# A change to a kernel

A Trainium2 kernel in Tile. Each change is traced through the code before it is run; then its result is given, and at the end why.

## The inputs

From the reference program:

~~~python
D_MODEL = 1024
BATCH = 1
SEQ = 1024
DEPTH = 1
A_HEADS = 4
A_QK_DIM = 64
A_V_DIM = 2 * A_QK_DIM
A_WIDTH = A_HEADS * A_V_DIM
B_PAIRS = ((128, 1), (512, 4), (2048, 16))
B_GROUPS = len(B_PAIRS)
B_HEADS = 4
B_HEAD_DIM = 128
B_WIDTH = B_HEADS * B_HEAD_DIM
B_BLOCK = 128
Q_BLOCK = 128
A_Q_COLS = A_HEADS * 2 * A_QK_DIM
A_K_COLS = A_HEADS * 2 * A_QK_DIM
A_V_COLS = A_HEADS * A_V_DIM
B_COLS = B_GROUPS * B_WIDTH
GATE_COLS = 2 * D_MODEL
IN_COLS = A_Q_COLS + A_K_COLS + A_V_COLS + 3 * B_COLS + GATE_COLS
D_FF = 2816
CONV_WIDTH = 3
ROPE_THETA = 10000.0
NORM_EPS = 1e-6
kernel_name = "hybrid_diffattn_dilated_convglu"
_drawn_inputs = setup_inputs
def setup_inputs(seed: int = 0) -> dict:
    key = jax.random.key(seed)
    ks = jax.random.split(key, 20)
    f32 = jnp.float32
    def nrm(k, shape, scale):
        return jax.random.normal(k, shape, f32) * scale
    def gain(k, shape):
        return 1.0 + 0.05 * jax.random.normal(k, shape, f32)
    x = jax.random.normal(ks[0], (BATCH, SEQ, D_MODEL), f32)
    offset = jax.random.randint(ks[1], (BATCH, 1), 0, 1024, dtype=jnp.int32)
    positions = (offset + jnp.arange(SEQ, dtype=jnp.int32)[None, :]).astype(jnp.int32)
    return {
        "x": x,
        "positions": positions,
        "pre_mix_g": gain(ks[2], (DEPTH, D_MODEL)),
        "w_in": nrm(ks[3], (DEPTH, D_MODEL, IN_COLS), D_MODEL ** -0.5),
        "diff_lambda": nrm(ks[4], (DEPTH, 4, A_QK_DIM), 0.1),
        "diff_head_g": gain(ks[5], (DEPTH, A_V_DIM)),
        "w_a_out": nrm(ks[6], (DEPTH, A_WIDTH, D_MODEL), A_WIDTH ** -0.5),
        "w_b_out": nrm(ks[7], (DEPTH, B_WIDTH, D_MODEL), B_WIDTH ** -0.5),
        "w_mix_out": nrm(ks[8], (DEPTH, D_MODEL, D_MODEL), D_MODEL ** -0.5),
        "post_mix_g": gain(ks[9], (DEPTH, D_MODEL)),
        "pre_ffn_g": gain(ks[10], (DEPTH, D_MODEL)),
        "w_up": nrm(ks[11], (DEPTH, D_MODEL, 2 * D_FF), D_MODEL ** -0.5),
        "conv_w": nrm(ks[12], (DEPTH, CONV_WIDTH, 2 * D_FF), CONV_WIDTH ** -0.5),
        "conv_b": nrm(ks[13], (DEPTH, 2 * D_FF), 0.01),
        "w_down": nrm(ks[14], (DEPTH, D_FF, D_MODEL), D_FF ** -0.5),
        "post_ffn_g": gain(ks[15], (DEPTH, D_MODEL)),
    }
def setup_inputs(seed=0):
    import zlib
    import numpy as np
    out = dict(_drawn_inputs(seed))
    spreads = {}
    factors = {'diff_lambda': 23.854, 'conv_b': 6.946}
    for name, (base, spread) in spreads.items():
        noise = np.random.default_rng([zlib.crc32(name.encode()), seed]).standard_normal(out[name].shape)
        drawn = base * np.exp(spread * noise) if base else spread * noise
        out[name] = __import__('jax').numpy.asarray(drawn.astype(out[name].dtype))
    for name, factor in factors.items():
        out[name] = (out[name] * factor).astype(out[name].dtype)
    return out
~~~

## The kernel

This version passes the check below. Parts that the changes do not touch are left out, as marked.

~~~python
import functools
import itertools
import math
from contextlib import ExitStack
import numpy as np
import concourse.bacc as bacc
import concourse.bass as bass
import concourse.tile as tile
from concourse import mybir
from concourse._compat import with_exitstack
from concourse.bass_utils import run_bass_kernel_spmd
from concourse.masks import make_identity
F32 = mybir.dt.float32
F32R = mybir.dt.float32r
I32 = mybir.dt.int32
AF = mybir.ActivationFunctionType
ALU = mybir.AluOpType
AX = mybir.AxisListType
PSUM = bass.MemoryType.PSUM
DRAM = bass.MemoryType.DRAM
P = 128
S = 1024
D = 1024
KC = D // P
AH, QK = 4, 64
BG, BH = 3, 4
DIL = (1, 4, 8)
FF = 2816
NF = FF // P
EPS = 1e-6
THETA = 10000.0
LAM_INIT = 0.8 - 0.6 * math.exp(0.0)
MAGIC = 12582912.0
C1 = 6.28125
C2 = 0.00193023681640625
C3 = 2 * math.pi - C1 - C2
NEG = -1.0e30
FULL = 3
NH = NF // 2
AHEAD, T1_AT, LAST = 4, 5, 7
MIX_UNITS = {3: (0,), 4: (1,), 5: (2, 4), 6: (3, 5), 7: (6, 7)}
START_GATES, A_FILLS, B_GATES = 2, ("pggg", "pvgg", "wpgg", "PVg"), 3
SLOTS = 18
LEFT_PAD = 32
FIRST_GATES = (0, 1, 2)
RSQRT_MAGIC = float(0x5F3759DF)
QA, KA, VA, QB, KB, VB, GT = 0, 512, 1024, 1536, 3072, 4608, 6144
def plan():
    order = [("t", GT + i * P) for i in FIRST_GATES]
    for pair in range(2):
        for h in (2 * pair, 2 * pair + 1):
            order += [("t", QA + h * P), ("t", KA + h * P)]
            if h % 2 == 0:
                order += [("v", VA + pair * 256, i) for i in range(2)]
    for pair in range(2):
        for g in range(BG):
            order += [("v", VB + g * 512 + pair * 256, i) for i in range(2)]
            for h in (2 * pair, 2 * pair + 1):
                order += [("t", QB + g * 512 + h * P), ("t", KB + g * 512 + h * P)]
    order += [("t", GT + i * P) for i in range(2 * KC) if i not in FIRST_GATES]
    return order
class Joined:
    def __init__(self, tiles):
        self.tiles = tiles
    def __getitem__(self, at):
        rows, cols = at
        n = cols.start // 512
        return self.tiles[n][rows, cols.start - n * 512 : cols.stop - n * 512]
@with_exitstack
def trunk(ctx: ExitStack, tc: tile.TileContext, a, out):
    nc = tc.nc
    dma = nc.sync.dma_start
    def open_pool(stack, name, bufs=1, side="left", **kw):
        if "space" not in kw:
            kw.update(side=side, reuse_waits="tile")
        return stack.enter_context(tc.tile_pool(name=name, bufs=bufs, **kw))
    edge = open_pool(ctx, "edge", side="right").tile([P, 24], F32, name="edge")
    cols, gpre, rstd = (edge[:, i * 8 : (i + 1) * 8] for i in range(3))
    const = open_pool(ctx, "const")
    tiny = open_pool(ctx, "tiny", bufs=4)
    wpool = open_pool(ctx, "wpool")
    dram = open_pool(ctx, "dram", space=DRAM)
    acc = open_pool(ctx, "acc", bufs=3, space=PSUM)
    pt = open_pool(ctx, "pt", bufs=2, space=PSUM)
    def psum(dt=F32, pool=acc, tag="acc"):
        return pool.tile([P, 512], dt, tag=tag, name=tag)
    raws_in = []
    def slot_w(pool=None, bufs=6):
        return [(pool or wpool).tile([P, 512], F32R, tag=t, name=n, bufs=bufs) for t, n in (("wh", "whi"), ("wl", "wlo"))]
    def load_raw(src):
        raw = raws_in[-1].tile([P, 512], F32, tag="raw", name="raw")
        dma(raw, src)
        return raw
    def load_unit(src, pool=None, tag="w", bufs=3, scale=None):
        if pool:
            hi, lo = (pool.tile([P, 1024], F32R, tag=t, name=n, bufs=bufs) for t, n in zip(tag, ("whi", "wlo")))
        else:
            hi, lo = (Joined(t) for t in zip(*(slot_w() for _ in range(2))))
        for sl in halves():
            raw = load_raw(src[:, sl])
            if scale is None:
                split(hi[:, sl], lo[:, sl], raw)
            else:
                nc.scalar.activation(hi[:, sl], raw, AF.Copy, scale=scale)
                nc.vector.scalar_tensor_tensor(lo[:, sl], raw, scale, hi[:, sl].bitcast(F32), op0=ALU.mult, op1=ALU.subtract)
        return hi, lo
    def sub(eng, lo, src, hi):
        eng.tensor_tensor(lo, src, hi.bitcast(F32), op=ALU.subtract)
    def split(hi, lo, src, eng=None):
        nc.scalar.activation(hi, src, AF.Copy)
        sub(eng or nc.vector, lo, src, hi)
    def mm3(o, sh, sl, mh, ml, first, last):
        nc.tensor.matmul(o, sh, mh, start=first, stop=False)
        nc.tensor.matmul(o, sl, mh, start=False, stop=False)
        nc.tensor.matmul(o, sh, ml, start=False, stop=last)
    def rsqrt(ss, n, pool, tag, eps=EPS):
        width = ss.shape[-1]
        v, y, w = (pool.tile([P, width], F32, tag=tag + c, name=tag + c) for c in "vyw")
        if isinstance(eps, float):
            nc.vector.tensor_scalar(v, ss, 1.0 / n, eps, op0=ALU.mult, op1=ALU.add)
        else:
            nc.vector.scalar_tensor_tensor(v, ss, 1.0 / n, eps, op0=ALU.mult, op1=ALU.add)
        nc.vector.tensor_scalar(y.bitcast(I32), v.bitcast(I32), -0.5, RSQRT_MAGIC, op0=ALU.mult, op1=ALU.add)
        f = 1.0
        for _ in range(3):
            if width == 1:
                nc.vector.tensor_scalar(w, y, y, v, op0=ALU.mult, op1=ALU.mult)
                nc.vector.tensor_scalar(y, w, -3.0 * f * f, y, op0=ALU.add, op1=ALU.mult)
            else:
                nc.vector.tensor_tensor(w, y, y, op=ALU.mult)
                nc.vector.tensor_tensor(w, w, v, op=ALU.mult)
                nc.vector.scalar_tensor_tensor(y, w, -3.0 * f * f, y, op0=ALU.add, op1=ALU.mult)
            f = -2.0 * f * f * f
        nc.vector.tensor_scalar(y, y, 1.0 / f, None, op0=ALU.mult)
        return y
    def halves():
        return [slice(i * 512, (i + 1) * 512) for i in range(2)]
    ident = const.tile([P, P], F32, name="ident")
    make_identity(nc, ident)
    ones = const.tile([P, LEFT_PAD], F32, name="ones")
    nc.vector.memset(ones, 1.0)
    half_pi = cols[:, 1:2]
    dma(gpre, a["pre_mix_g"])
    ghead = const.tile([P, 1], F32, name="ghead")
    tab_d = dram.tile([3, P, S], F32, name="tab_d")
    oa_d = dram.tile([AH, P, S], F32, name="oa_d")
    ob_d = dram.tile([BH, P, S], F32, name="ob_d")
    og_d = dram.tile([BH, BG, P, S], F32, name="og_d")
    st_d = dram.tile([BH, BG, 2, S], F32, name="st_d")
    e_d = dram.tile([BH, BG, S], F32, name="e_d")
    v_d = dram.tile([4, S, 256], F32, name="v_d")
    gt_d = dram.tile([2 * KC, P, S], F32, name="gt_d")
    x2_d = dram.tile([S, D], F32, name="x2_d")
    c_d = dram.tile([NF, P, S], F32, name="c_d")
    w_in, order = a["w_in"], plan()
    where = {k: i for i, k in enumerate(order)}
    xs = ExitStack()
    xg = open_pool(xs, "xg")
    xh = xg.tile([P, KC, S], F32R, name="xh")
    xl = xg.tile([P, KC, S], F32R, name="xl")
    def proj_t(col, evacuate):
        wh, wl = load_unit(w_in[where[("t", col)]])
        for half, sl in enumerate(halves()):
            ps = psum()
            for k in range(KC):
                w = slice(k * P, (k + 1) * P)
                mm3(ps, wh[:, w], wl[:, w], xh[:, k, sl], xl[:, k, sl], k == 0, k == KC - 1)
                if k == KC - 1:
                    evacuate(half, sl, ps)
                if k % 2:
                    yield 0.5
    def put_gate(i, sl, ps):
        t = rt.tile([P, 512], F32, tag="t2", name="gate")
        nc.vector.tensor_tensor(t, ps, rstd_row[:, sl], op=ALU.mult)
        nc.scalar.dma_start(gt_d[i][:, sl], t)
    def gate(i):
        return proj_t(GT + i * P, lambda half, sl, ps: put_gate(i, sl, ps))
    due, clock = [], [0]
    def later(n, fn):
        due.append((clock[0] + n, fn))
        due.sort(key=lambda d: d[0])
    def jobs(todo, weight=lambda i: 1):
        for i, fn in enumerate(todo):
            with tc.high_priority(offset=30):
                fn()
            clock[0] += 1
            n = sum(t <= clock[0] for t, _ in due)
            yield weight(i) / (n + 1)
            for _ in range(n):
                with tc.high_priority(offset=30):
                    due.pop(0)[1]()
                yield weight(i) / (n + 1)
    def rest_due(weight):
        n = len(due)
        while due:
            with tc.high_priority(offset=30):
                due.pop(0)[1]()
            yield weight / n
    def interleave(steps, weight, *fills):
        size = sum(n for _, n in fills)
        fill = itertools.chain(*(f for f, _ in fills))
        done = past = 0
        for w in steps:
            past += w
            while done * weight < size * past:
                piece = next(fill, None)
                if piece is None:
                    break
                done += piece
        for _ in fill:
            pass
    attn = ExitStack()
    rt = open_pool(attn, "rt", side="right", bufs=2)
    raws_in.append(rt)
    ps_s = open_pool(attn, "ps_s", bufs=2, space=PSUM)
    ps_o = open_pool(attn, "ps_o", space=PSUM)
    tabs = open_pool(attn, "tabs", side="right")
    rstd_row = tabs.tile([P, S], F32, name="rstd_row")
    slots = open_pool(attn, "slots", side="right")
    st_a = ExitStack()
    def slot(name, shape=(P, S), dt=F32R):
        return slots.tile(list(shape), dt, tag="slot", name=name, bufs=SLOTS)
    def new_tabs():
        return [tabs.tile([P, S], F32, tag=t, name=t) for t in ("cos", "sin")]
    def tables(sin, cos, tmp):
        pos = tmp.tile([P, S], I32, tag="kk", name="pos")
        ang = tmp.tile([P, S], F32, tag="ang", name="ang")
        kk = tmp.tile([P, S], F32, tag="kk", name="kk")
        dma(pos, a["positions"].partition_broadcast(P))
        nc.vector.tensor_copy(ang, pos)
        nc.vector.tensor_scalar(ang, ang, cols[:, 0:1], None, op0=ALU.mult)
        for dst, off in ((sin, 0.0), (cos, 0.25)):
# ... lines 233 to 241 left out
    def load_tabs(first, n):
        cos, sin = new_tabs()
        for q in range(P // n):
            to = slice(q * n, (q + 1) * n)
            dma(cos[to], tab_d[0][first : first + n])
            dma(sin[to], tab_d[1 if q % 2 else 2][first : first + n])
        return cos, sin
    nlam = const.tile([P, 1], F32, name="nlam")
    with ExitStack() as st0:
        prep = open_pool(st0, "prep")
        ssx = prep.tile([P, 8], F32, name="ssx")
        raws = [prep.tile([P, 1024], F32, tag=f"raw{n}", name="raw") for n in range(len(FIRST_GATES))]
        first = [[Joined(t) for t in zip(*(slot_w() for _ in range(2)))] for _ in FIRST_GATES]
        xts = {}
        def load_first(c0, c1):
            for n, i in enumerate(FIRST_GATES):
                dma(raws[n][:, c0:c1], w_in[where[("t", GT + i * P)]][:, c0:c1])
        def split_first(c0, c1):
            for n in range(len(FIRST_GATES)):
                split(*(t[:, c0:c1] for t in first[n]), raws[n][:, c0:c1], nc.gpsimd if n == 1 else None)
        def load_x(k, parts=1):
            xts[k] = prep.tile([P, S], F32, tag="xt", name="xt", bufs=3)
            for n in range(parts):
                sl = slice(n * S // parts, (n + 1) * S // parts)
                dma(xts[k][:, sl], a["xT"][k][:, sl])
        def split_x(k, parts=1):
            for n in range(parts):
                sl = slice(n * S // parts, (n + 1) * S // parts)
                nc.scalar.activation(xh[:, k, sl], xts[k][:, sl], AF.Copy, scale=gpre[:, k : k + 1])
                nc.vector.scalar_tensor_tensor(xl[:, k, sl], xts[k][:, sl], gpre[:, k : k + 1], xh[:, k, sl].bitcast(F32),
                                               op0=ALU.mult, op1=ALU.subtract)
        zeros = prep.tile([P, 256], F32, tag="kk", name="zeros")
# ... lines 274 to 298 left out
        for n, i in enumerate(FIRST_GATES):
            t = prep.tile([P, S], F32, tag=f"raw{n}", name="gate")
# ... lines 301 to 303 left out
        for m in range(8):
            t = prep.tile([P, D], F32, tag="xt", name="xn", bufs=3)
            dma(t, a["x"][m * P : (m + 1) * P, :])
            sq = prep.tile([P, D], F32, tag="kk", name="sq")
# ... lines 308 to 312 left out
        tab = [prep.tile([P, S], F32, tag="xt", name=n, bufs=3) for n in ("sin", "cos")]
        tables(*tab, prep)
        neg = prep.tile([P, S], F32, tag="xt", name="neg", bufs=3)
# ... lines 316 to 323 left out
        for t, to in zip((tab[1], tab[0], neg), tab_d):
            dma(to, t)
        cos_a, sin_a = load_tabs(64, 32)
        lv = prep.tile([P, 4 * QK], F32, name="lv")
        dma(lv, a["diff_lambda"].partition_broadcast(P))
        lp = prep.tile([P, 2, QK], F32, name="lp")
        lv4 = lv.rearrange("p (a b d) -> p a b d", a=2, b=2)
        nc.vector.tensor_tensor(lp, lv4[:, :, 0, :], lv4[:, :, 1, :], op=ALU.mult)
        ls = prep.tile([P, 2], F32, name="ls")
        nc.vector.tensor_reduce(ls, lp, axis=AX.X, op=ALU.add)
        le = prep.tile([P, 2], F32, name="le")
# ... lines 335 to 337 left out
    def rotated(ps, cos, sin, sl, quarter):
        t1 = rt.tile([P, 512], F32, tag="t1", name="t1")
        t2 = rt.tile([P, 512], F32, tag="t2", name="t2")
        for q in range(P // quarter):
            src, dst = slice((q ^ 1) * quarter, ((q ^ 1) + 1) * quarter), slice(q * quarter, (q + 1) * quarter)
            nc.scalar.activation(t1[dst], ps[src], AF.Copy)
        nc.vector.tensor_tensor(t2, ps, cos[:, sl], op=ALU.mult)
        nc.vector.tensor_tensor(t1, t1, sin[:, sl], op=ALU.mult)
        nc.vector.tensor_tensor(t2, t2, t1, op=ALU.add)
        return t2
    def v_tiles(i):
        return [slot(t, (P, 4, 256)) for t in ("vh", "vl")]
    def proj_v(col, res, wk=None, via=None, dil=1, ms=range(8)):
        us = [load_unit(w_in[where[("v", col, i)]]) for i in range(2)]
        for m in ms:
            ps = psum()[:, :256]
            tk = slice(m * P, (m + 1) * P)
            for k in range(KC):
                wh, wl = us[k // 4]
                w = slice((k % 4) * 256, (k % 4 + 1) * 256)
                nc.tensor.matmul(ps, xh[:, k, tk], wh[:, w], start=k == 0, stop=False)
                nc.tensor.matmul(ps, xl[:, k, tk], wh[:, w], start=False, stop=False)
                nc.tensor.matmul(ps, xh[:, k, tk], wl[:, w], start=False, stop=k == KC - 1)
                if k == KC // 2 - 1:
                    yield 0.5
            r = rstd[:, m : m + 1]
            if via is None:
                if m % 4 == 0:
                    res.append(v_tiles(m // 4))
                h, l = (t[:, m % 4] for t in res[-1])
                nc.scalar.activation(h, ps, AF.Copy, scale=r)
                nc.vector.scalar_tensor_tensor(l, ps, r, h.bitcast(F32), op0=ALU.mult, op1=ALU.subtract)
            else:
                if m % 2 == 0:
                    vr = wk.tile([P, 2, 256], F32, tag="vraw", name="vraw", bufs=2)
                nc.scalar.activation(vr[:, m % 2], ps, AF.Copy, scale=r)
                if m % 2:
                    nc.scalar.dma_start(via.rearrange("(m p) c -> p m c", p=P)[:, m - 1 : m + 1], vr)
            yield 0.5
        if via is not None:
            n = S // dil // P
            src = via.rearrange("(ih p r) c -> p r ih c", r=dil, ih=n)
            for i in range(2):
                v = slot("vperm", (P, 4 // n, n, 256), F32)
                for ih in range(n):
                    dma(v[:, :, ih], src[:, i * 4 // n : (i + 1) * 4 // n, ih])
                h, l = v_tiles(i)
                split(h, l, v.rearrange("p r ih c -> p (r ih) c"))
                res.append((h, l))
    def turned(blocks, pool, bufs):
        ps = psum(F32, pt, "pt")
        for n, t in enumerate(blocks):
            nc.tensor.transpose(ps[:, n * P : (n + 1) * P], t, ident)
        w = len(blocks) * P
        o = pool.tile([P, 2, 512], F32R, tag="pt", name="pt", bufs=bufs)
        split(o[:, 0, :w], o[:, 1, :w], ps[:, :w])
        return o[:, :, :w].rearrange("p t (n q) -> p t n q", q=P)
    def pv(o, vs, uses, hh, first, last):
        c = slice(hh * P, (hh + 1) * P)
        for n, (b, q0, q1, t) in enumerate(uses):
            nc.tensor.matmul(o[:, :, q0 : q1 + 1], vs[b // 4][0][:, b % 4, c], t, start=first and n == 0, stop=False)
        for n, (b, q0, q1, t) in enumerate(reversed(uses), 1):
            nc.tensor.matmul(o[:, 0, q0 : q1 + 1], vs[b // 4][1][:, b % 4, c], t[:, 0], start=False,
                             stop=last and n == len(uses))
    wk_a = open_pool(st_a, "work_a", side="right")
    mask_a = wk_a.tile([P, 512], F32, name="mask_a")
    nc.gpsimd.memset(mask_a, 0.0)
    nc.gpsimd.affine_select(out=mask_a[:, 512 - P :], in_=mask_a[:, 512 - P :], compare_op=ALU.is_ge, fill=NEG, base=0,
                            pattern=[[-1, P]], channel_multiplier=1)
    u, v = slice(0, 64), slice(64, 128)
    def proj_a(h, res):
        q0, q1, k0, k1, l0, l1 = (slot(n) for n in ("q0", "q1", "k0", "k1", "l0", "l1"))
        res += [q0, q1, k0, k1, l0, l1]
        def put_q(half, sl, ps):
            t = rotated(ps, cos_a, sin_a, sl, 32)
            nc.scalar.activation(q0[u, sl], t[u], AF.Copy)
            nc.scalar.activation(q1[v, sl], t[v], AF.Copy)
            nc.vector.tensor_tensor(q0[v, sl], t[u], q0[u, sl].bitcast(F32), op=ALU.subtract)
            nc.vector.tensor_tensor(q1[u, sl], t[v], q1[v, sl].bitcast(F32), op=ALU.subtract)
        def put_k(half, sl, ps):
            t = rotated(ps, cos_a, sin_a, sl, 32)
            for part, kk in ((u, k0), (v, k1)):
                nc.scalar.activation(kk[u, sl], t[part], AF.Copy)
                nc.scalar.activation(kk[v, sl], t[part], AF.Copy)
            for part, kk, ll in ((u, k0, l0), (v, k1, l1)):
                for to in (u, v):
                    nc.vector.tensor_tensor(ll[to, sl], t[part], kk[part, sl].bitcast(F32), op=ALU.subtract)
        yield from proj_t(QA + h * P, put_q)
        yield from proj_t(KA + h * P, put_k)
    def attend_a(h, i, ops, vs, out_sb, pair):
        q0, q1, k0, k1, l0, l1 = ops
        scale = QK ** -0.5
        if i // 4 not in out_sb:
            out_sb[i // 4] = (wk_a.tile([P, 512], F32, tag="osb", name="osb", bufs=2),
                              tiny.tile([P, 4], F32, tag="eps4", name="eps4", bufs=2))
        osb, eps4 = out_sb[i // 4]
        qs = slice(i * P, (i + 1) * P)
        w = (i + 1) * P
        chunks = [(c, min(w, c + 512)) for c in range(0, w, 512)]
        mx = tiny.tile([P, 2, 2], F32, tag="mx", name="mx")
        sc = []
        for c, (qq, kk, ll) in enumerate(((q0, k0, l0), (q1, k1, l1))):
            s_sb = wk_a.tile([P, S], F32, tag="s", name="s", bufs=4)
            sc.append(s_sb)
            for n, (c0, c1) in enumerate(chunks):
                ps = psum(F32, ps_s, "s")[:, : c1 - c0]
                nc.tensor.matmul(ps, qq[:, qs], kk[:, c0:c1], start=True, stop=False)
                nc.tensor.matmul(ps, qq[:, qs], ll[:, c0:c1], start=False, stop=True)
                mask = mask_a[:, 512 - (c1 - c0) :] if c1 == w else mask_a[:, 0:1].to_broadcast([P, 512])
                nc.vector.tensor_tensor_reduce(
                    out=s_sb[:, c0:c1], in0=ps, in1=mask, scale=1.0, scalar=-3.0e38,
                    op0=ALU.add, op1=ALU.max, accum_out=mx[:, c, n : n + 1])
        if len(chunks) == 2:
            nc.vector.tensor_tensor(mx[:, :, 0], mx[:, :, 0], mx[:, :, 1], op=ALU.max)
        negm = tiny.tile([P, 2], F32, tag="negm", name="negm")
        nc.vector.tensor_scalar(negm, mx[:, :, 0], -scale, None, op0=ALU.mult)
        den = tiny.tile([P, 2], F32, tag="den", name="den")
        for c in range(2):
            nc.scalar.activation(sc[c][:, :w], sc[c][:, :w], AF.Exp, bias=negm[:, c : c + 1], scale=scale,
                                 accum_out=den[:, c : c + 1])
        rc = tiny.tile([P, 1], F32, tag="rc", name="rc")
        nc.vector.reciprocal(rc, den[:, 1:2])
        ratio = tiny.tile([P, 1], F32, tag="ratio", name="ratio")
        nc.vector.scalar_tensor_tensor(ratio, rc, den[:, 0:1], nlam, op0=ALU.mult, op1=ALU.mult)
        nc.vector.scalar_tensor_tensor(sc[0][:, :w], sc[1][:, :w], ratio, sc[0][:, :w], op0=ALU.mult, op1=ALU.add)
        nc.vector.scalar_tensor_tensor(eps4[:, i % 4 : i % 4 + 1], den[:, 0:1], EPS, den[:, 0:1], op0=ALU.mult, op1=ALU.mult)
        pair.append(sc[0])
        if i % 2 == 0:
            return
        two, po, ts = list(pair), [], {}
        pair.clear()
        groups = [[(b, n) for b in (2 * g, 2 * g + 1) for n in range(2) if b < i or n] for g in range((i + 1) // 2)]
        def turn(g):
            t = turned([two[n][:, b * P : (b + 1) * P] for b, n in groups[g]], wk_a, 3)
            for b in {b for b, _ in groups[g]}:
                at = [x for x, (bb, _) in enumerate(groups[g]) if bb == b]
                ts[b] = t[:, :, at[0] : at[-1] + 1]
        def add(b):
            if b == 0:
                po.append(psum(F32, ps_o, "o").rearrange("p (t n q) -> p t n q", n=2, t=2))
            uses = [(b, 0, 1, ts[b])] + ([(i, 1, 1, ts[i])] if b == i - 1 else [])
            pv(po[0], vs, uses, h % 2, b == 0, b == i - 1)
            if b == i - 1:
                o = osb[:, (i % 4 - 1) * P : (i % 4 + 1) * P].rearrange("p (n q) -> p n q", n=2)
                nc.scalar.activation(o, po[0][:, 0], AF.Copy)
                nc.vector.tensor_tensor(o, po[0][:, 1], o, op=ALU.add)
                if i % 4 == 1:
                    head_norm(h, i // 4, osb, eps4)
        def do(*todo):
            def fn():
                for f, x in todo:
                    f(x)
            return fn
        n = len(groups)
        later(1, do(*[(turn, g) for g in range(min(n, 2))]))
        if n > 2:
            later(1, do((turn, 2)))
            later(1, do((add, 0)))
        if n > 3:
            later(1, do((add, 1), (turn, 3)))
        for b in range({1: 0, 2: 0, 3: 1, 4: 2}[n], i):
            later(2, do((add, b)))
    def head_norm(h, half, osb, eps4):
        sq = rt.tile([P, 512], F32, tag="t1", name="sq")
        nc.scalar.activation(sq, osb, AF.Square)
        cols = slice(half * 512, (half + 1) * 512)
        spread = []
        def sums():
            ps = psum(F32, ps_o, "o")
            for b in range(4):
                c, o = slice(b * P, (b + 1) * P), ps[:, b : b + 1]
                nc.tensor.matmul(o, sq[:, c], ones[:, 0:1], start=True, stop=True)
            r = rsqrt(ps[:, :4], P, tiny, "rh", eps4)
            spread.append(rt.tile([P, 4, P], F32, tag="t2", name="spread"))
            nc.vector.tensor_copy(spread[0], r.unsqueeze(2).to_broadcast([P, 4, P]))
        def norm():
            rr = psum(F32, pt, "pt")
            for b in range(4):
                nc.tensor.transpose(rr[:, b * P : (b + 1) * P], spread[0][:, b], ident)
            nc.vector.tensor_tensor(osb, rr, osb, op=ALU.mult)
            dma(oa_d[h][:, cols], osb)
        later(1, sums)
        later(3, norm)
    free_gates = [i for i in range(2 * KC) if i not in FIRST_GATES]
    def gates(n):
        todo = [free_gates.pop(0) for _ in range(n)]
        return itertools.chain(*(gate(i) for i in todo)), 4 * n
    def run(gen):
        for _ in gen:
            pass
    tabs_b, wk_b = [], []
    def proj_b(g, h, res):
        dil = DIL[g]
        qh, ql, kh, kl = (slot(n) for n in ("qh", "ql", "kh", "kl"))
        res += [qh, ql, kh, kl]
        n = 512 // dil
        def put(hi, lo):
            def evacuate(half, sl, ps):
                t = rotated(ps, *tabs_b, sl, 64).rearrange("p (i r) -> p r i", r=dil)
                o, l = (t_.rearrange("p (r i) -> p r i", r=dil)[:, :, half * n : (half + 1) * n] for t_ in (hi, lo))
                nc.scalar.activation(o, t, AF.Copy)
                nc.vector.tensor_tensor(l, t, o.bitcast(F32), op=ALU.subtract)
            return evacuate
        yield from proj_t(QB + g * 512 + h * P, put(qh, ql))
        yield from proj_t(KB + g * 512 + h * P, put(kh, kl))
    steps = [(pair, g, h) for pair in range(2) for g in range(BG) for h in (2 * pair, 2 * pair + 1)]
    ops_b = {s: [] for s in steps}
    vs_b = {s[:2]: [] for s in steps}
    def values_of(pair, g):
        col = VB + g * 512 + pair * 256
        if g == 0:
            return proj_v(col, vs_b[pair, g])
        return proj_v(col, vs_b[pair, g], wk_b[0], v_d[pair * 2 + g - 1], DIL[g])
    def a_weight(i):
        return i + 5 if i % 2 else i + 1
    with st_a:
        ops = [[] for _ in range(AH)]
        vs = [[] for _ in range(AH // 2)]
        run(gates(START_GATES)[0])
        run(proj_v(VA, vs[0]))
        run(proj_a(0, ops[0]))
        for h in range(AH):
            out_sb, pair = {}, []
            todo = [functools.partial(attend_a, h, i, ops[h], vs[h // 2], out_sb, pair) for i in (6, 7, 4, 5, 2, 3, 0, 1)]
            kinds = {
                "p": lambda: (proj_a(h + 1, ops[h + 1]), 8),
                "v": lambda: (proj_v(VA + 256, vs[1], ms=range(4)), 4),
                "w": lambda: (proj_v(VA + 256, vs[1], ms=range(4, 8)), 4),
                "g": lambda: gates(1),
                "P": lambda: (proj_b(0, 0, ops_b[steps[0]]), 8),
                "V": lambda: (values_of(0, 0), 8),
            }
            if h + 1 == AH:
                tabs_b += load_tabs(0, 64)
            fills = [kinds[c]() for c in A_FILLS[h]]
            if h + 1 < AH:
                interleave(jobs(todo, a_weight), 52, *fills)
            else:
                interleave(itertools.chain(jobs(todo, a_weight), rest_due(12)), 64, *fills)
    st_b = ExitStack()
    wk_b.append(open_pool(st_b, "work_b", side="right"))
    mask_b = wk_b[0].tile([P, 2 * P], F32, name="mask_b")
    nc.gpsimd.memset(mask_b, 0.0)
    nc.gpsimd.affine_select(out=mask_b[:, :P], in_=mask_b[:, :P], compare_op=ALU.is_ge, fill=NEG, base=0,
                            pattern=[[1, P]], channel_multiplier=-1)
    nc.gpsimd.affine_select(out=mask_b[:, P:], in_=mask_b[:, P:], compare_op=ALU.is_ge, fill=NEG, base=0,
                            pattern=[[-1, P]], channel_multiplier=1)
    mask_2 = wk_b[0].tile([P, P], F32, name="mask_2")
    nc.gpsimd.tensor_copy(mask_2, mask_b[:, P:])
    for n in range(2):
        t = mask_2.rearrange("p (k r) -> p r k", r=2)[:, n]
        nc.vector.tensor_scalar(t, t, cols[:, 2 + n : 3 + n], None, op0=ALU.add)
    def attend_b(g, h, jj, ops, vs, sbs):
        qh, ql, kh, kl = ops
        scale = P ** -0.5
        if jj == 0:
            sbs.append(wk_b[0].tile([P, S], F32, tag="osb", name="osb", bufs=1))
            sbs.append(tiny.tile([P, 2, 8], F32, tag="stat", name="stat", bufs=3))
        osb, stat = sbs
        spans = []
        at = 0
        for j in (2 * jj, 2 * jj + 1):
            prev = (g == 0 and j > 0) or (g == 1 and j % 2 == 1)
            kb = [j - 1, j] if prev else [j]
            spans.append((j, kb, at))
            at += len(kb) * P
        ps = psum(F32, ps_s, "s")
        for j, kb, a0 in spans:
            w, k = slice(a0, a0 + len(kb) * P), slice(kb[0] * P, (j + 1) * P)
            qs = slice(j * P, (j + 1) * P)
            mm3(ps[:, w], qh[:, qs], ql[:, qs], kh[:, k], kl[:, k], True, True)
        s_sb = wk_b[0].tile([P, 512], F32, tag="bs", name="bs", bufs=2)
        mx = tiny.tile([P, 2], F32, tag="bmx", name="bmx")
        for j, kb, a0 in spans:
            w = slice(a0, a0 + len(kb) * P)
            mask = mask_2 if g == 2 else mask_b[:, (2 - len(kb)) * P :]
            nc.vector.tensor_tensor_reduce(out=s_sb[:, w], in0=ps[:, w], in1=mask, scale=1.0, scalar=-3.0e38,
                                           op0=ALU.add, op1=ALU.max, accum_out=mx[:, j % 2 : j % 2 + 1])
        at = [j % 2 * 4 + jj if g == 1 else j for j in (2 * jj, 2 * jj + 1)]
        nc.vector.tensor_scalar(stat[:, 0, at[0] : at[1] + 1 : at[1] - at[0]], mx, -scale, None, op0=ALU.mult)
        for j, kb, a0 in spans:
            w = slice(a0, a0 + len(kb) * P)
            nc.scalar.activation(s_sb[:, w], s_sb[:, w], AF.Exp, bias=stat[:, 0, at[j % 2] : at[j % 2] + 1], scale=scale,
                                 accum_out=stat[:, 1, at[j % 2] : at[j % 2] + 1])
        blocks = sorted(((n, b, a0 + c * P) for n, (j, kb, a0) in enumerate(spans) for c, b in enumerate(kb)),
                        key=lambda t: (t[1] != 2 * jj, t[1]))
        blocks = [list(b) for _, b in itertools.groupby(blocks, key=lambda t: t[1])]
        shared = len(blocks[0]) == 2
        uses = []
        def turn():
            t = turned([s_sb[:, c : c + P] for bs in blocks for _, _, c in bs], wk_b[0], 2)
            n = 0
            for bs in blocks:
                uses.append((bs[0][1], bs[0][0], bs[-1][0], t[:, :, n : n + len(bs)]))
                n += len(bs)
        def values():
            po = psum(F32, ps_o, "o").rearrange("p (t j q) -> p t j q", j=2, t=2)
            for us in [uses] if shared else [[us] for us in uses]:
                pv(po, vs, us, h % 2, True, True)
            hi, lo = po[:, 0], po[:, 1]
            if g == 0:
                to = osb[:, 2 * jj * P : 2 * (jj + 1) * P].rearrange("d (j q) -> d j q", j=2)
            elif g == 1:
                to = osb.rearrange("d (j q r) -> d r j q", r=4, j=2)[:, jj]
            else:
                to = osb.rearrange("d (i r) -> d r i", r=8)[:, 2 * jj : 2 * jj + 2]
            nc.scalar.activation(to, hi, AF.Copy)
            nc.vector.tensor_tensor(to, lo, to, op=ALU.add)
            if jj == 3:
                store_b(g, h, osb, stat)
        later(1, turn)
        later(2, values)
    def store_b(g, h, osb, stat):
        dma(og_d[h, g], osb)
        to = st_d[h, g]
        if g == 2:
            for i in range(2):
                dma(to[i].rearrange("(i r) -> i r", r=8), stat[:, i])
        else:
            later(1, lambda: put_stats(g, to, stat))
    def put_stats(g, to, stat):
        n = 16 if g == 0 else 4
        ps = psum(F32, pt, "pt")[:n]
        rows = rt.tile([P, 512], F32, tag="t1", name="rows")[:n]
        if g == 0:
            nc.tensor.transpose(ps[:, :P], stat.rearrange("p a j -> p (a j)"), ident)
            nc.scalar.activation(rows[:, :P], ps[:, :P], AF.Copy)
            dma(to.rearrange("a (j p) -> (a j) p", p=P), rows[:, :P])
        else:
            for r in range(4):
                nc.tensor.transpose(ps[:, r * P : (r + 1) * P], stat.rearrange("p a (ih r) -> p r (a ih)", r=4)[:, r], ident)
            nc.scalar.activation(rows.rearrange("q (p r) -> q r p", r=4), ps.rearrange("q (r p) -> q r p", r=4), AF.Copy)
            dma(to.rearrange("a (ih t) -> (a ih) t", ih=2), rows)
    def merge(h, to=None):
        got = {}
        def load_stats():
            r = got["r"] = tiny.tile([P, BG, 2, 8], F32, tag="mr", name="mr", bufs=2)
            dma(r, st_d[h].rearrange("g a (p c) -> p g a c", c=8))
        def weigh():
            r = got["r"]
            nm, den = r[:, :, 0], r[:, :, 1]
            m = tiny.tile([P, 8], F32, tag="mm", name="mm", bufs=2)
            nc.vector.tensor_tensor(m, nm[:, 0], nm[:, 1], op=ALU.min)
            nc.vector.tensor_tensor(m, m, nm[:, 2], op=ALU.min)
            e = tiny.tile([P, BG, 8], F32, tag="me", name="me", bufs=2)
            for g in range(BG):
                nc.vector.tensor_tensor(e[:, g], m, nm[:, g], op=ALU.subtract)
            nc.scalar.activation(e, e, AF.Exp)
            f = tiny.tile([P, BG, 8], F32, tag="mf", name="mf", bufs=2)
            nc.vector.tensor_tensor(f, e, den, op=ALU.mult)
            nc.vector.tensor_tensor(m, f[:, 0], f[:, 1], op=ALU.add)
            nc.vector.tensor_tensor(m, m, f[:, 2], op=ALU.add)
            nc.vector.reciprocal(m, m)
            for g in range(BG):
                nc.vector.tensor_tensor(e[:, g], e[:, g], m, op=ALU.mult)
            dma(e_d[h].rearrange("g (p c) -> p g c", c=8), e)
        def load(half):
            sl = halves()[half]
            wt = wk_b[0].tile([P, BG, 512], F32, tag="mw", name="mw", bufs=1)
            for g in range(BG):
                dma(wt[:, g], e_d[h, g, sl].partition_broadcast(P))
            og = wk_b[0].tile([P, BG, 512], F32, tag="og", name="og", bufs=1)
            dma(og, og_d[h].rearrange("g p s -> p g s")[:, :, sl])
            got[half] = wt, og
        def add(half):
            sl = halves()[half]
            wt, og = got.pop(half)
            nc.vector.tensor_tensor(og, og, wt, op=ALU.mult)
            nc.vector.tensor_tensor(og[:, 0], og[:, 0], og[:, 1], op=ALU.add)
            nc.vector.tensor_tensor(og[:, 0], og[:, 0], og[:, 2], op=ALU.add)
            if to is not None:
                split(to[0][h][:, sl], to[1][h][:, sl], og[:, 0])
            else:
                dma(ob_d[h][:, sl], og[:, 0])
        def both():
            add(0)
            load(1)
        return list(zip((0, 1, 2, 4, 6), (load_stats, weigh, lambda: load(0), both, lambda: add(1))))
    def load_o(o, src, h, n=None):
        t = slot("ot", dt=F32)
        dma(t, src[h])
        if n is None:
            return lambda: split(o[0][h], o[1][h], t)
        later(n, lambda: split(o[0][h], o[1][h], t))
    for n, (pair, g, h) in enumerate(steps[:-1]):
        todo = [functools.partial(attend_b, g, h, jj, ops_b[pair, g, h], vs_b[pair, g], sbs) for sbs in [[]] for jj in range(4)]
        nxt = steps[n + 1]
        fills = [(proj_b(nxt[1], nxt[2], ops_b[nxt]), 8)]
        if h % 2 == 0 and n + 2 < len(steps):
            ahead = values_of(*steps[n + 2][:2])
            fills.append((itertools.islice(ahead, 8), 4))
        elif h % 2:
            fills.append((ahead, 4))
        interleave(jobs(todo), 4, *fills)
        if pair == 1 and g < 2 and h == 2:
            for i, fn in merge(g):
                later(i, fn)
    pair, g, h = steps[-1]
    oa = [[slot(n) for _ in range(AH)] for n in ("oah", "oal")]
    load_o(oa, oa_d, 0, 1)
    load_o(oa, oa_d, 1, 1)
    later(1, lambda: load_o(oa, oa_d, 2, 2))
    later(2, lambda: load_o(oa, oa_d, 3, 2))
    ob = []
    for i, fn in merge(2, ob):
        later(i + 1, fn)
    todo = [functools.partial(attend_b, g, h, jj, ops_b[pair, g, h], vs_b[pair, g], sbs) for sbs in [[]] for jj in range(4)]
    interleave(jobs(todo), 4, gates(B_GATES))
    xs.close()
    st_o = ExitStack()
    st2 = ExitStack()
    ym = open_pool(st2, "ym")
    ya = [ym.tile([P, S], F32, tag=f"y{d}", name=f"ya{d}") for d in range(KC)]
    mid_b = open_pool(st_o, "mid_b")
    ob += [[mid_b.tile([P, S], F32R, tag=f"{n}{h}", name=n) for h in range(BH)] for n in ("obh", "obl")]
    def branch(w_out, o, first, gate_tile, get_psum, scale=None):
        gts = []
        for d2 in range(KC // 2):
# ... lines 756 to 773 left out
    for i, fn in merge(BH - 1, ob):
        later(2 * i + 3, fn)
    for d, half, sl, ps, gt in branch(a["w_a_out"], oa, 0, lambda: slot("gl", dt=F32), psum, ghead):
        nc.vector.tensor_tensor(ya[d][:, sl], ps, gt[:, sl], op=ALU.mult)
        clock[0] += 1
# ... lines 779 to 788 left out
    mh = mixp.tile([P, KC, S], F32R, name="mh")
    ml = mixp.tile([P, KC, S], F32R, name="ml")
    uf = open_pool(st_x, "uf", side="right")
    psums = itertools.cycle([lambda: psum(), lambda: psum(F32, acc2, "acc2")])
    def any_psum():
        return next(psums)()
    with st2:
        wm = open_pool(st2, "wm", side="right")
        us = [None] * 8
        with st_o:
            gp = open_pool(st_o, "gates_b", side="right")
            def gate_tile():
                return gp.tile([P, S], F32, tag="gl", name="gl", bufs=4)
# ... lines 802 to 809 left out
        gpost = res.tile([P, D], F32, name="gpost", bufs=1)
        dma(gpost, a["post_mix_g"].partition_broadcast(P))
        gpre2 = res.tile([P, D], F32, name="gpre2", bufs=1)
        dma(gpre2, a["pre_ffn_g"].partition_broadcast(P))
        turn_h2 = []
        def turn_rows(tk, hn):
            for q in range(2):
                pst = psum(F32, pt, "pt")
                for b in range(4):
                    c = (q * 4 + b) * P
                    nc.tensor.transpose(pst[:, b * P : (b + 1) * P], hn[:, c : c + P], ident)
                o, l = (t[:, q * 4 : q * 4 + 4, tk] for t in (mh, ml))
                split(o, l, pst.rearrange("p (b q) -> p b q", b=4))
        def mix_row(ps, m, half, ks):
            tk = slice(m * P, (m + 1) * P)
            for k in ks:
                wh, wl = us[half * 4 + k // 2]
                w = slice((k % 2) * 512, (k % 2 + 1) * 512)
                nc.tensor.matmul(ps, mh[:, k, tk], wh[:, w], start=k == 0, stop=False)
                nc.tensor.matmul(ps, ml[:, k, tk], wh[:, w], start=False, stop=False)
                nc.tensor.matmul(ps, mh[:, k, tk], wl[:, w], start=False, stop=k == KC - 1)
# ... lines 831 to 833 left out
        for m in range(8):
            tk = slice(m * P, (m + 1) * P)
            x2 = res.tile([P, D], F32, tag="x2", name="x2")
            dma(x2, a["x"][tk, :])
            hn = res.tile([P, D], F32, tag="hn", name="hn", bufs=3)
            sm = tiny.tile([P, 2], F32, tag="sm", name="sm")
# ... lines 840 to 851 left out
            ss = tiny.tile([P, 1], F32, tag="ss1", name="ss1")
# ... lines 853 to 858 left out
            s2 = tiny.tile([P, 1], F32, tag="ss1", name="ss2")
# ... lines 860 to 863 left out
        cw = uf.tile([P, 2 * NF + 4, 4], F32, name="cw")
        dma(cw[:, : 2 * NF], a["conv"])
        def new_u(pool=uf):
            u = pool.tile([P, 2 + S + 30], F32, tag="u", name="u", bufs=2)
            nc.gpsimd.memset(u[:, 0:2], 0.0)
            return u[:, : 2 + S]
        def up(f, part):
            wh, wl = load_unit(a["w_up"][2 * f + part])
            uu = new_u()
            for half, sl in enumerate(halves()):
                ps = any_psum()
                for k in range(KC):
                    w = slice(k * P, (k + 1) * P)
                    mm3(ps, wh[:, w], wl[:, w], mh[:, k, sl], ml[:, k, sl], k == 0, k == KC - 1)
                nc.scalar.activation(uu[:, 2 + half * 512 : 2 + (half + 1) * 512], ps, AF.Copy)
                yield uu
# ... lines 880 to 888 left out
    def gated(f, us):
        cs = []
        for part, u in enumerate(us):
            col = f + part * NF
            c = cv.tile([P, S], F32, tag="c", name="c", bufs=3)
            nc.scalar.activation(c, u[:, 2:], AF.Identity, scale=cw[:, col, 2:3], bias=cw[:, col, 3:4])
            nc.vector.scalar_tensor_tensor(c, u[:, 1 : 1 + S], cw[:, col, 1:2], c, op0=ALU.mult, op1=ALU.add)
            nc.vector.scalar_tensor_tensor(c, u[:, 0:S], cw[:, col, 0:1], c, op0=ALU.mult, op1=ALU.add)
            cs.append(c)
        nc.scalar.activation(cs[0], cs[0], AF.Gelu_apprx_tanh)
        nc.vector.tensor_tensor(cs[0], cs[0], cs[1], op=ALU.mult)
        dma(c_d[f], cs[0])
    pieces = []
    def full(f):
        us = []
        for part in range(2):
            for uu in first_ups[part] if f == 0 else up(f, part):
                for _ in range(min(len(pieces), 3)):
                    pieces.pop(0)()
            us.append(uu)
        gated(f, us)
    b11, b12, b21, b22 = ([t[:, k, t_] for t in (mh, ml)] for k in ks for t_ in ts)
    tt = {}
    def new_sum(name, x, ys, eng=None):
        t = tt[name] = sums.tile([P, 4, 512], F32, tag=name, name=name)
        f = lambda v: v.bitcast(F32)
        if isinstance(ys, list):
            d = sums.tile([P, 4, 512], F32, tag="d", name="d")
            (eng or nc.vector).tensor_tensor(t, f(x[0]), f(ys[0]), op=ALU.subtract)
            nc.gpsimd.tensor_tensor(d, f(x[1]), f(ys[1]), op=ALU.subtract)
            nc.vector.tensor_tensor(t, t, d, op=ALU.add)
        else:
            nc.vector.tensor_tensor(t, f(x[0]), ys, op=ALU.subtract)
            nc.vector.tensor_tensor(t, t, f(x[1]), op=ALU.add)
    def split_sum(name, to=None):
        to = to or [xw.tile([P, 4, 512], F32R, tag=name + p, name=name + p) for p in "hl"]
        pieces.extend(functools.partial(split, *(t[:, k] for t in to), tt[name][:, k]) for k in range(4))
        return to
# ... lines 927 to 943 left out
    def weights(f):
        a11, a12, a21, a22 = (load_raw(a["w_up"][2 * f + part][:, sl]) for part in range(2) for sl in halves())
        ws = {}
        def put(name, src):
            ws[name] = slot_w(wb if len(ws) % 2 else None)
            split(*ws[name], src)
        def combined(name, x, y, op):
            t = mid.tile([P, 512], F32, tag="s", name=name, bufs=4)
            nc.vector.tensor_tensor(t, x, y, op=op)
            return t
# ... lines 954 to 963 left out
    def seven(f, ws, early=()):
        us = [new_u(uf if f % 2 else mid) for _ in range(2)]
        c11, c12, c21, c22 = (u[:, 2 + h * 512 : 2 + (h + 1) * 512] for u in us for h in range(2))
        ops = dict(p1=("a11", b11), p6=("s2", t2), p2=("a12", b21), p7=("s3", t3), p5=("s1", t1), p4=("a22", t4), p3=("s4", b22))
        got = {}
        def made(p):
            if p not in got:
                w, x = ops[p]
                got[p] = any_psum()
                for k in range(4):
                    c = slice(k * P, (k + 1) * P)
                    mm3(got[p], ws[w][0][:, c], ws[w][1][:, c], x[0][:, k], x[1][:, k], k == 0, k == 3)
            return got[p]
        def plus(to, p, x):
            nc.vector.tensor_tensor(to, made(p), x, op=ALU.add)
# ... lines 979 to 989 left out
    def g_at(i, j, f):
        return c_d[j * NH + f][:, halves()[i]]
    def w_at(j, k, f):
        return a["w_down"][j * NH + f][:, halves()[k]]
    operands = {}
    def put(step, *srcs):
        operands[step] = []
        for src in srcs:
            operands[step].append(next(places)())
            split(*operands[step][-1], src)
    places = iter([lambda: slot_w(early, 2), slot_w] * 2 + [slot_w] * 4)
    ws = weights(FULL)
    for f in range(FULL, NF):
# ... lines 1003 to 1013 left out
    def row(name, stack, side):
        pool = open_pool(stack, name, side=side)
        return [pool.tile([P, 512], F32, tag=f"{name}{f}", name=name) for f in range(NH)]
# ... lines 1017 to 1021 left out
    gpost2 = yp.tile([P, D], F32, name="gpost2")
    ys = [yp.tile([P, D], F32, tag=f"y{m}", name="y") for m in range(8)]
    bv = row("bv", st_bv, "left")
    def around():
        for n in itertools.count():
            yield (lambda: slot_w(dw, 5)) if n % 11 < 5 else slot_w
    places = around()
    order = ("p1", "p5", "p6", "p7", "p3", "p2", "p4")
    steps = [(p, f) for p in order for f in range(NH)]
    raw_of = {}
    def tt(o, x, y, op=ALU.subtract):
        nc.vector.tensor_tensor(o, x, y, op=op)
# ... lines 1034 to 1079 left out
    def product(n, m):
        p, f = steps[n]
        (gh, gl), (wh, wl) = operands[n]
        tk = slice(m * P, (m + 1) * P)
        nc.tensor.matmul(banks[m], gh[:, tk], wh, start=f == 0, stop=False)
        nc.tensor.matmul(banks[m], gl[:, tk], wh, start=False, stop=False)
        nc.tensor.matmul(banks[m], gh[:, tk], wl, start=False, stop=f == NH - 1)
# ... lines 1087 to 1104 left out
    def sum_squares(y, to):
        sq = norms.tile([P, 512], F32, tag="sq", name="sq", bufs=2)
        nc.scalar.activation(sq, y, AF.Square, accum_out=to)
    def load_x2(r):
        x2 = norms.tile([P, D], F32, tag="x2", name="x2", bufs=3)
        dma(x2, x2_d[r * P : (r + 1) * P, :])
        return x2
    r4 = []
    def norm_first():
        tt(s4[:, 0], s4[:, 0], s4[:, 1], ALU.add)
        r4.append(rsqrt(s4[:, 0], D, norms, "r4"))
    def finish(m):
        x2 = load_x2(m)
        nc.vector.tensor_tensor(ys[m], ys[m], gpost2, op=ALU.mult)
        nc.vector.scalar_tensor_tensor(x2, ys[m], r4[0][:, m : m + 1], x2, op0=ALU.mult, op1=ALU.add)
        dma(out[m * P : (m + 1) * P, :], x2)
    sums = [tiny.tile([P, 2], F32, tag="sm", name="sd") for _ in range(4)]
    prepared = loaded = 0
    def reach(n, upto, fn):
        while n < min(upto, len(steps)):
            fn(n)
            n += 1
        return n
    for n, (p, f) in enumerate(steps):
# ... lines 1129 to 1135 left out
        if last and f == NH - 3:
# ... lines 1137 to 1140 left out
            def wider():
                for n in range(16):
                    yield (lambda: slot_w(more, 5)) if n % 3 == 0 and n < 15 else next(old)
                yield from old
            places = wider()
        with tc.high_priority(offset=60 if n == 0 else 0):
            prepared = reach(prepared, n + (6 if n == 0 else 5) + (2 * (f - NH + 4) if last else 6 if p == "p4" else 0), prepare)
        if p == "p2" and f == 0:
            st_az.close()
            norms = open_pool(ctx, "norms", side="right")
            s4 = norms.tile([P, 2, 4], F32, name="s4")
# ... lines 1152 to 1169 left out
    for m in range(4):
# ... lines 1171 to 1178 left out
        ss = tiny.tile([P, 1], F32, tag="ss1", name="ss1")
# ... lines 1180 to 1184 left out
def units(w, rows, cols):
    return np.ascontiguousarray(w.reshape(rows, P, cols).transpose(1, 0, 2)).reshape(P, rows * cols)
# ... lines 1187 to 1221 left out
def kernel(**inputs):
    arrays = layout(inputs)
    nc = bacc.Bacc("TRN2", target_bir_lowering=False, num_devices=1, dynamic_dma_scratch_size=1024)
    args = {k: nc.dram_tensor(f"in_{k}", v.shape, mybir.dt.from_np(v.dtype), kind="ExternalInput").ap()
            for k, v in arrays.items()}
    out = nc.dram_tensor("out_0", (S, D), F32, kind="ExternalOutput").ap()
    with tile.TileContext(nc, schedule_with_timeline_sim=True) as tc:
        trunk(tc, args, out)
    r = run_bass_kernel_spmd(nc, [{f"in_{k}": v for k, v in arrays.items()}], core_ids=[0])
    return np.asarray(r.results[0]["out_0"]).reshape(1, S, D)
~~~

## The check

Each version is built for the chip and then run in the instruction-level simulator with its race detector on. The run must end, and the outputs must be finite and agree with the reference within bounds. A version can fail by a data race, a semaphore race, a deadlock, NaN or inf, wrong values, a read of memory that it has not written, or a refusal by the build. The simulator fills memory that was never written with NaN and refuses most reads of bytes that still belong to an earlier tile. Tile gives a tile its slot at its first write; tiles of one tag take their slots in the order in which the code first writes them, while other ready work may be reordered; a deadlock over slots is found when the kernel is built.

## Change 1, to the kernel above

~~~diff
--- before.py
+++ after.py
@@ -39,7 +39,7 @@
 NH = NF // 2
 AHEAD, T1_AT, LAST = 4, 5, 7
 MIX_UNITS = {3: (0,), 4: (1,), 5: (2, 4), 6: (3, 5), 7: (6, 7)}
-START_GATES, A_FILLS, B_GATES = 2, ("pggg", "pvgg", "wpgg", "PVg"), 3
+START_GATES, A_FILLS, B_GATES = 2, ("gpgg", "pvgg", "wpgg", "PVg"), 3
 SLOTS = 18
 LEFT_PAD = 32
 FIRST_GATES = (0, 1, 2)
@@ -554,8 +554,8 @@
         ops = [[] for _ in range(AH)]
         vs = [[] for _ in range(AH // 2)]
         run(gates(START_GATES)[0])
+        run(proj_a(0, ops[0]))
         run(proj_v(VA, vs[0]))
-        run(proj_a(0, ops[0]))
         for h in range(AH):
             out_sb, pair = {}, []
             todo = [functools.partial(attend_a, h, i, ops[h], vs[h // 2], out_sb, pair) for i in (6, 7, 4, 5, 2, 3, 0, 1)]
~~~

### Trace

1. Hunks, in order.
   - `A_FILLS[0]` goes from "pggg" to "gpgg": head 0's fill order. It touches tags `wh`/`wl`, `raw`, `acc`, `t1`, `t2`, `slot`, and `gt_d`.
   - `run(proj_a(0, ops[0]))` now precedes `run(proj_v(VA, vs[0]))`. The first-write order of ten `slot` tiles changes, and so does that of the weight and `acc` tiles.

2. Does either projection read weights by position in the stream? Both index by key: `w_in[where[("t", col)]]` and `w_in[where[("v", col, i)]]`. `plan()` is unedited and its printed lines do not read `A_FILLS`. The body of `layout` is left out, but nothing printed ties it to issue order. The same rows are fetched.

3. Who writes what the moved `proj_a(0)` reads? `cos_a, sin_a = load_tabs(64, 32)` runs inside the `st0` block, before `with st_a`. `xh`/`xl` are filled in the preparation (call lines left out) and are already read by `run(gates(START_GATES)[0])`. `rotated` takes `ps`, `cos`, `sin`. The slices `u`, `v` are set above `proj_a`. `proj_v(VA)` reads `rstd`, whose writers are in or before that block. `proj_a` reads nothing of `vs[0]`, and `proj_v` reads nothing of `ops[0]`.

4. `attend_a` for head 0 needs both sets. `todo` passes `ops[0]` and `vs[0]`, and both `run` calls finish before the loop. `ops` has six tiles when unpacked, and `vs[0]` has two pairs, appended at m=0 and m=4. Closed.

5. Slots, 18 of them. Start: a0 takes 6, v0 takes 4. Head 0: a1 takes 6, total 16. Head 1: a2 takes 6 and the first half of v1 takes 2. With a0's six finished the live count is 4+6+6+2 = 18, the same as before the change. Head 2: "w" takes 2 and a3 takes 6, while a1 and then v0 are released. Could strict rotation stall in the new order? a0 = 0-5, v0 = 6-9, a1 = 10-15, a2 = 16,17,0-3, v1 = 4,5 then 6,7, a3 = 8-13. In head 1 only a0's slots are retaken; the old order would have retaken v0's 0-3 there. In head 2, 6-9 need v0, whose last readers are head 1's deferred adds. These were queued with `later(2, ...)`, so they come due by clock 18, and they read only tiles already written. Neither allocation view gives a cycle.

6. Slot sizes: `(P, S)` and `(P, 4, 256)` both hold 4096 bytes per partition, so an exchange of positions does not alter extents.

7. Weight slots, bufs=6. `proj_t` takes two `wh` and two `wl`; `proj_v` takes four of each. The generators run one after another at the start and in `itertools.chain`, so a unit's readers follow its loads before the next needs more. a0's last K unit holds 2 and v0 takes 4, which is exactly 6. `raw` has two buffers, each freed by its split.

8. Gate count: "gpgg" still has three g. Pops are 2+3+2+2+1+3 = 13 = 16-3. `kinds[c]()` is evaluated eagerly; the popped gate numbers keep their order, and each writes its own `gt_d[i]`.

9. Fill pacing in head 0: size is 4+8+4+4 = 20. The weights by position are 1,6,3,8,5,10,7,12, sum 52, equal to the constant. `proj_a(1)` now spans pieces 4 to 12, and `for _ in fill` drains any rest. Head 1 therefore gets a full `ops[1]`.

10. Can the delayed `proj_a(1)` collide with `head_norm` on `t1`/`t2` (bufs=2)? i=5 runs at clock 3, its last add is due at 5, `sums` at 6 and `norm` at 8. Past weight 28 to 33 gives about 10.8 to 12.7 pieces, so the last `put_k` can fall while `spread` holds one `t2`. `rotated` needs one `t1` and one `t2`, and the other `t2` slot serves it. If slots were taken in turn instead, the waiting writer would need `norm`, which needs only `spread`, `pt` and `osb`. The second spread of the head comes at clock 10, after 8, so two are never held. Head 1 already meets this overlap: `sums` at 10 and `norm` at 12 while `proj_a(2)` runs. `sq` in `t1` leaves one `t1` slot too.

11. PSUM: `acc` bufs=3, and each projection tile is evacuated by its own `put_*` or by the `vh`/`vl` lines. `ps_s`, `ps_o` and `pt` keep their order of use. Each projection matmul group still opens, in its own bank, with start at k == 0, as the Trainium skill's PSUM page asks (the first matmul clears the written bits of that bank). Operands and engines are unchanged.

12. Arithmetic is identical, only reordered. The riskiest new access is the late `rotated` write to `t2` beside a live `spread`, closed by `bufs=2` with `later(3, norm)` before the next `sums`. No fault follows from the printed lines, so the forecast is a pass.

Verdict before the run: it passes the check (chance of passing: 91 in 100).

### Result

The version passed the check. It also gave the right result on a Trainium2 chip.

## Why change 1 passed

A near version read memory that it had not written, or went out of bounds:

~~~text
RuntimeError: Attempt to read data for sbuf tensor vh_1134 (id: 169) accessed memory that's uninitialized
~~~

From that version to this one:

~~~diff
--- before.py
+++ after.py
@@ -40,5 +40,5 @@
 AHEAD, T1_AT, LAST = 4, 5, 7
 MIX_UNITS = {3: (0,), 4: (1,), 5: (2, 4), 6: (3, 5), 7: (6, 7)}
-START_GATES, A_FILLS, B_GATES = 2, ("vwgpgg", "pvgg", "wpgg", "PVg"), 3
+START_GATES, A_FILLS, B_GATES = 2, ("gpgg", "pvgg", "wpgg", "PVg"), 3
 SLOTS = 18
 LEFT_PAD = 32
@@ -556,4 +556,5 @@
         run(gates(START_GATES)[0])
         run(proj_a(0, ops[0]))
+        run(proj_v(VA, vs[0]))
         for h in range(AH):
             out_sb, pair = {}, []
@@ -561,6 +562,6 @@
             kinds = {
                 "p": lambda: (proj_a(h + 1, ops[h + 1]), 8),
-                "v": lambda: (proj_v(VA + (h + 1) // 2 * 256, vs[(h + 1) // 2], ms=range(4)), 4),
-                "w": lambda: (proj_v(VA + (h + 1) // 2 * 256, vs[(h + 1) // 2], ms=range(4, 8)), 4),
+                "v": lambda: (proj_v(VA + 256, vs[1], ms=range(4)), 4),
+                "w": lambda: (proj_v(VA + 256, vs[1], ms=range(4, 8)), 4),
                 "g": lambda: gates(1),
                 "P": lambda: (proj_b(0, 0, ops_b[steps[0]]), 8),
~~~

The easiest break is the order between the value projection and the deferred adds. `pv` reads `vs[b // 4][0][:, b % 4, c]`, and Python issue order alone decides whether those bytes have been written. `run(proj_v(VA, vs[0]))` completes all eight values of `m` before head 0's first job, and `run(proj_a(0, ops[0]))` completes the six operands. Neither reads the other's result, so their exchange is harmless.

The near version drops that `run` and makes the values inside the fills "vwgpgg", size 28, weight 52. Recounting `interleave`, `add(0)` comes after 2.5 fill units, with blocks 0 and 1 written. By `add(4)`, past is 8.5 and 5.0 units are done, so block 4 has just been written. The next yield raises past to 9.0. The test 5.0·52 = 260 < 28·9.0 = 252 is false, so no piece runs, and `add(5)` reads block 5 of a `vh` tile of which only block 4 has been written. The message names `vh_1134` as uninitialized; block 5 is the likely part, since the message does not name it. The deciding rule comes from the code and the message: a read issued before its write has no producer.

The trace in hindsight. The forecast was right. Steps 3 and 4 decided it: both `run` calls finish before the loop, and neither projection reads the other's result. Step 10 is false in "Past weight 28 to 33 gives about 10.8 to 12.7 pieces": the job after which clock 6 is reached carries past from 23 to 33, which gives about 8.8 to 12.7 units, and `sums` is issued at about 26.3, or 10.1 units. Its conclusion survives. The result settles the doubts of steps 5 and 10 about slots: the build found no deadlock. Steps 2 and 3 leaned on the left-out `layout` and on left-out preparation lines, and said so.

To carry over. When a projection is moved between an up-front `run` and paced fills, count the fill pieces issued before each deferred reader, block by block; a tile that exists may still lack the block being read.
